# A change to a kernel

A Trainium2 kernel in raw Bass. Each change is traced through the code before it is run; then its result is given, and at the end why.

## The inputs

From the reference program:

~~~python
D_MODEL = 2048
BATCH = 1
SEQ = 256
DEPTH = 2
CHUNK = 64
Q_BLOCK = 128
D_DIFF = D_MODEL // 2
DIFF_HEAD_DIM = 128
DIFF_QK_HALF = DIFF_HEAD_DIM // 2
N_DIFF_HEADS = D_DIFF // DIFF_HEAD_DIM
DIFF_SCALE = 1.0 / math.sqrt(DIFF_QK_HALF)
D_POOL = D_MODEL // 4
POOL_WINDOWS = (2, 4, 8, 16)
N_POOL_GROUPS = len(POOL_WINDOWS)
POOL_GROUP = D_POOL // N_POOL_GROUPS
CONV_CH = D_MODEL // 4
CONV_K = 31
D_IN = 3 * D_DIFF + D_POOL + 2 * CONV_CH
D_MIX = D_DIFF + D_POOL + CONV_CH
D_FF = ((8 * D_MODEL // 3 + 127) // 128) * 128
FFN_CONV_K = 3
RMS_EPS = 1e-6
LN_EPS = 1e-5
kernel_name = "hybrid_diffattn_pool_conformer_convffn"
_drawn_inputs = setup_inputs
def setup_inputs(seed: int = 0) -> dict:
    key = jax.random.key(seed)
    ks = jax.random.split(key, 24)
    f32 = jnp.float32
    nrm = lambda k, shape, scale: jax.random.normal(k, shape, f32) * scale
    L = DEPTH
    return {
        "x": jax.random.normal(ks[0], (BATCH, SEQ, D_MODEL), f32),
        "norm_mix": 1.0 + nrm(ks[1], (L, D_MODEL), 0.05),
        "w_in": nrm(ks[2], (L, D_MODEL, D_IN), D_MODEL ** -0.5),
        "lam_q1": nrm(ks[3], (L, DIFF_QK_HALF), 0.1),
        "lam_k1": nrm(ks[4], (L, DIFF_QK_HALF), 0.1),
        "lam_q2": nrm(ks[5], (L, DIFF_QK_HALF), 0.1),
        "lam_k2": nrm(ks[6], (L, DIFF_QK_HALF), 0.1),
        "diff_head_gain": 1.0 + nrm(ks[7], (L, N_DIFF_HEADS, DIFF_HEAD_DIM), 0.05),
        "pool_w": nrm(ks[8], (L, N_POOL_GROUPS, POOL_GROUP, POOL_GROUP), POOL_GROUP ** -0.5),
        "pool_scale": 1.0 + nrm(ks[9], (L, D_POOL), 0.1),
        "conv_dw_w": nrm(ks[10], (L, CONV_K, CONV_CH), CONV_K ** -0.5),
        "conv_dw_b": nrm(ks[11], (L, CONV_CH), 0.02),
        "conv_ln_g": 1.0 + nrm(ks[12], (L, CONV_CH), 0.05),
        "conv_ln_b": nrm(ks[13], (L, CONV_CH), 0.02),
        "conv_pw_w": nrm(ks[14], (L, CONV_CH, CONV_CH), CONV_CH ** -0.5),
        "conv_pw_b": nrm(ks[15], (L, CONV_CH), 0.02),
        "w_out": nrm(ks[16], (L, D_MIX, D_MODEL), D_MIX ** -0.5),
        "norm_ffn": 1.0 + nrm(ks[17], (L, D_MODEL), 0.05),
        "w_ffn_in": nrm(ks[18], (L, D_MODEL, 2 * D_FF), D_MODEL ** -0.5),
        "ffn_conv_w": nrm(ks[19], (L, FFN_CONV_K, D_FF), FFN_CONV_K ** -0.5),
        "ffn_conv_b": nrm(ks[20], (L, D_FF), 0.02),
        "w_ffn_out": nrm(ks[21], (L, D_FF, D_MODEL), D_FF ** -0.5),
        "final_norm": 1.0 + nrm(ks[22], (D_MODEL,), 0.05),
    }
def setup_inputs(seed=0):
    import zlib
    import numpy as np
    out = dict(_drawn_inputs(seed))
    spreads = {}
    factors = {'conv_dw_b': 3.396, 'conv_ln_b': 7.193, 'conv_pw_b': 4.502, 'ffn_conv_b': 4.652}
    for name, (base, spread) in spreads.items():
        noise = np.random.default_rng([zlib.crc32(name.encode()), seed]).standard_normal(out[name].shape)
        drawn = base * np.exp(spread * noise) if base else spread * noise
        out[name] = __import__('jax').numpy.asarray(drawn.astype(out[name].dtype))
    for name, factor in factors.items():
        out[name] = (out[name] * factor).astype(out[name].dtype)
    return out
~~~

## The kernel

This version passes the check below. Parts that the changes do not touch are left out, as marked.

~~~python
import math
LAYERS = 2
DM = 2048
S = 256
P = 128
KC = DM // P
NH = 8
HALF = 64
CHUNK = 64
FF = 5504
FC = FF // P
POOL_WINDOWS = (2, 4, 8, 16)
CONV_K = 31
PAD = CONV_K - 1
NT = 4
RING = 4
PB = 8
PIECE = PB * P
A_COLS = (3584, 4096, 2048, 0, 1024, 512, 1536, 2560, 3072)
CV, CG, V0, Q0, K0, Q1, K1, V1, PO = range(9)
A_TILES = (4, 4, 2, 4, 4, 4, 4, 2, 4)
A_BANKS = ((0, 1, 2, 3), (0, 1, 2, 3), (0, 1)) + ((2, 3, 0, 1),) * 4 + ((2, 3), (0, 1, 2, 3))
B_CHUNKS = (12, 13, 14, 15, 0, 1, 2, 3, 8, 9, 10, 11, 4, 5, 6, 7)
CJ = FC // NT
CR = FC - CJ * NT
DP = (FC + 1) // 2
A0 = 0
B0 = A0 + 9 * 8
C0 = B0 + 4 * 8
CT = C0 + CJ * 16
D0 = CT + 12
# ... lines 32 to 37 stand in the diff
TD = TT + 2 * NT
TILES = TD + 16
CREDIT = 8
P_NF, P_NN, P_HG, P_PS, P_DW = 0, 16, 32, 40, 44
P_DB = P_DW + 4 * CONV_K
P_LG, P_LB, P_PB = P_DB + 4, P_DB + 8, P_DB + 12
P_FF = P_DB + 16
P_LI = P_FF + 4 * FC
# ... lines 46 to 56 left out
def group_ends():
    ends = [(g * 8 + 7, TA[g] + A_TILES[g] - 1) for g in range(9)]
# ... lines 59 to 63 left out
    return ends
ENDS = dict(group_ends())
SLOT_INCS = PIECES - len(ENDS)
def slot_count(idx):
# ... lines 68 to 74 stand in the diff
    from concourse import mybir
    from contextlib import ExitStack
    f32, f32r = mybir.dt.float32, mybir.dt.float32r
    ALU, ACT, AX = mybir.AluOpType, mybir.ActivationFunctionType, mybir.AxisListType
    ctx = ExitStack()
    with ctx:
        def sb(name, shape, dt=f32, where=ctx):
            return where.enter_context(nc.sbuf_tensor(name, shape, dt))
        def sem(name):
            return ctx.enter_context(nc.semaphore(name))
        x = sb("x", [P, KC, S])
        xg = sb("xg", [P, KC, 2 * S], f32r)
        raw = sb("raw", [P, RING, PIECE])
        whi = sb("whi", [P, RING, PIECE], f32r)
        wlo = sb("wlo", [P, RING, PIECE], f32r)
# ... lines 90 to 94 left out
        rstd = sb("rstd", [P, S + 2])
        ssq = sb("ssq", [P, S])
        win1 = sb("win1", [P, 2, PAD + S])
        sq = sb("sq", [P, 2, S])
        half = sb("half", [P, NT, S])
        gt = sb("gt", [P, NT, S + 2])
        y = sb("y", [P, NT, S])
        with ExitStack() as mixers:
            mix = sb("mix", [P, KC, 2 * S], f32r, mixers)
            qT = sb("qT", [P, NH, S], f32, mixers)
            kT = sb("kT", [P, NH, S], f32, mixers)
            v = sb("v", [P, 2, NH * P], f32, mixers)
            glu = sb("glu", [P, NT, PAD + S], f32, mixers)
# ... lines 108 to 114 left out
            win0 = sb("win0", [P, 2, PAD + S], f32, mixers)
# ... lines 116 to 121 left out
        hidden = sb("hidden", [P, FC, 2 * S], f32r)
        ps = [ctx.enter_context(nc.psum_tensor(f"bank{b}", [P, 512], f32)) for b in range(8)]
        S0, S1, AT = ps[4], ps[5], ps[6]
        OUT = AT[:, 0:S]
        MISC = ps[7][:, 0:S]
        POOLED = [ps[4][:, 0:S], ps[5][:, 0:S], MISC, ps[6][:, 0:S]]
# ... lines 128 to 135 left out
        acc_done = sem("acc_done")
        evacuated = sem("evacuated")
# ... lines 138 to 148 left out
        half_landed, half_hi = sem("half_landed"), sem("half_hi")
        lam_loaded = sem("lam_loaded")
        lam_dots = sem("lam_dots")
        lam_exp = sem("lam_exp")
# ... lines 153 to 159 stand in the diff
        pconv_done = sem("pconv_done")
        presummed = sem("presummed")
        lnsum_done = sem("lnsum_done")
        mean_ready = sem("mean_ready")
        centred = sem("centred")
        squared = sem("squared")
        lnsq_done = sem("lnsq_done")
        lnstd_ready = sem("lnstd_ready")
        normed = sem("normed")
        swish_ready = sem("swish_ready")
# ... lines 170 to 176 stand in the diff
        exp_ready = sem("exp_ready")
        norms_ready = sem("norms_ready")
        first_map = sem("first_map")
        att_ready = sem("att_ready")
# ... lines 181 to 183 left out
        head_copied = sem("head_copied")
        head_sq = sem("head_sq")
        head_rms = sem("head_rms")
        head_scaled = sem("head_scaled")
# ... lines 188 to 194 stand in the diff
        mixp_ready = sem("mixp_ready")
        gate_ready = sem("gate_ready")
        tap_ready = sem("tap_ready")
# ... lines 198 to 201 left out
        hidden_ready = sem("hidden_ready")
        prescaled = sem("prescaled")
        final_scaled, pool_scaled = sem("final_scaled"), sem("pool_scaled")
# ... lines 205 to 212 stand in the diff
        class Steps:
            def __init__(self, eng, s):
                self.eng, self.sem, self.base, self.n = eng, s, 0, 0
            def rebase(self, base):
                self.base, self.n = base, 0
            def step(self, ins):
                ins.then_inc(self.sem, 1)
                self.n += 1
# ... lines 221 to 224 left out
        def _(sp):
            sp.dma_start(par[:, P_NN:P_NN + KC], params[LAYERS][:, 0:KC]).then_inc(gain_loaded, 16)
            first_loads = ((0, 2), (2, 2), (4, 4))
            for s, (c, n) in enumerate(first_loads):
# ... lines 229 to 246 left out
            for q, (c, n) in enumerate(STORES):
# ... lines 248 to 255 left out
        def _(act):
            def gain_hi(c, gains):
                nc.scalar.activation(xg[:, c, 0:S], x[:, c, :], ACT.Copy,
                                     scale=par[:, gains + c:gains + c + 1]).then_inc(xhi_ready, 1)
# ... lines 260 to 263 left out
            for c in range(FIRST_X):
# ... lines 265 to 267 left out
                if c in (1, 3):
                    s, first = c // 2, 0
                    if s == 0:
                        first = PIECE // 2
                        act.wait_ge(half_landed, 16)
                        nc.scalar.activation(whi[:, 0, 0:first], raw[:, 0, 0:first], ACT.Copy).then_inc(half_hi, 1)
                    act.wait_ge(raw_landed[s], 16)
                    nc.scalar.activation(whi[:, s, first:], raw[:, s, first:], ACT.Copy).then_inc(hi_ready, 1)
            act.dma_start(con[:], consts).then_inc(consts_loaded, 16)
            with act.Fori(0, LAYERS) as l:
                def hi(idx, rel, count=None):
# ... lines 279 to 281 left out
                    if isinstance(idx, int):
# ... lines 283 to 285 left out
                        elif old in ENDS:
                            act.wait_ge(acc_done, l * TILES + ENDS[old] + 1)
                        else:
                            act.wait_ge(slot_free, l * SLOT_INCS + slot_count(old))
                    elif count[0] == "tile":
                        act.wait_ge(acc_done, count[1])
                    else:
                        act.wait_ge(slot_free, count[1])
                    nc.scalar.activation(whi[:, s, :], raw[:, s, :], ACT.Copy).then_inc(hi_ready, 1)
                def halves(tile, banks):
# ... lines 296 to 308 stand in the diff
                        act.wait_ge(evacuated, l * TILES + tile + i + 1 + CREDIT)
                        gain_hi(c, gains)
                def rms(n):
                    act.wait_ge(stat_done, l * 2 + n + 1)
                    w = S + 2 if n == 0 else S
                    nc.scalar.activation(rstd[:, 0:w], ps[4][:, 0:w], ACT.Sqrt, bias=eps[:, 0:1],
                                         scale=1.0 / DM).then_inc(rms_ready, 1)
                hooks = {}
                def at(idx, fn, *args):
                    hooks.setdefault(idx, []).append((fn, args))
# ... lines 319 to 323 left out
                def load_params():
                    act.wait_ge(evacuated, l * TILES + CREDIT)
                    act.wait_ge(xg_ready, l * 32 + KC)
# ... lines 327 to 335 left out
                        .then_inc(poolw_landed, 16)
                def lam_exps():
                    act.wait_ge(params_loaded, (l + 1) * 16)
# ... lines 339 to 345 stand in the diff
                    nc.scalar.activation(y[:, 0, :], MISC, ACT.Copy, scale=1.0 / (4 * P)).then_inc(mean_ready, 1)
                def ln_square():
                    act.wait_ge(centred, l + 1)
                    nc.scalar.activation(y[:], gt[:, :, 0:S], ACT.Square).then_inc(squared, 1)
                def ln_std():
                    act.wait_ge(lnsq_done, l + 1)
                    nc.scalar.activation(y[:, 0, :], MISC, ACT.Sqrt, bias=eps[:, 1:2],
                                         scale=1.0 / (4 * P)).then_inc(lnstd_ready, 1)
                def swish():
                    act.wait_ge(normed, l + 1)
                    for i in range(4):
                        nc.scalar.activation(gt[:, i, 0:S], gt[:, i, 0:S], ACT.Silu, bias=par[:, P_LB + i:P_LB + i + 1],
                                             scale=par[:, P_LG + i:P_LG + i + 1]).then_inc(swish_ready, 1)
# ... lines 359 to 369 left out
                def scale_first(h):
# ... lines 371 to 373 left out
                    for b in range(2):
                        nc.scalar.activation(att[:, b * P:P + 2 * P * b], E[:, h % 2, 0, b * P:P + 2 * P * b], ACT.Copy,
                                             scale=rs[:, h, 2 * b:2 * b + 1]).then_inc(first_map, 1)
# ... lines 377 to 388 left out
                def heads_rms(q):
                    act.wait_ge(head_sq, l * 16 + 8 * q + 8)
                    nc.scalar.activation(hr[:, 4 * q:4 * q + 4, :], hs[:, 4 * q:4 * q + 4, :], ACT.Sqrt,
                                         bias=eps[:, 0:1], scale=1.0 / P).then_inc(head_rms, 1)
                def head_hi(h, region):
                    act.wait_ge(headT_done, l * NH + h + 1)
                    nc.scalar.activation(mix[:, h, 0:S], region, ACT.Copy,
                                         scale=par[:, P_HG + h:P_HG + h + 1]).then_inc(hhi_ready, 1)
                def pool_hi(*tiles):
                    for i in tiles:
                        act.wait_ge(pool_done, l * 4 + i + 1)
                        nc.scalar.activation(mix[:, 8 + i, 0:S], POOLED[i], ACT.Copy,
                                             scale=par[:, P_PS + i:P_PS + i + 1]).then_inc(phi_ready, 1)
                def gate_halves(j, tile, nt):
                    if isinstance(j, int) and j == 0:
                        act.wait_ge(evacuated, l * TILES + TC + CREDIT)
                    else:
                        act.wait_ge(hidden_ready, l * FFG + j)
                    halves(tile, range(nt))
                def gate_taps(j, nt):
                    act.wait_ge(gate_ready, l * FFG + j + 1)
                    for i in range(nt):
                        col = P_FF + (j * NT + i) * 4
                        nc.scalar.activation(y[:, i, :], gt[:, i, 2:S + 2], ACT.Identity,
                                             bias=par[:, bass.ds(col + 3, 1)],
                                             scale=par[:, bass.ds(col + 2, 1)]).then_inc(tap_ready, 1)
                def gate_silu(j, nt):
                    act.wait_ge(taps_done, l * FC + j * NT + nt)
                    nc.scalar.activation(y[:, 0:nt, :], y[:, 0:nt, :], ACT.Silu).then_inc(silu_ready, 1)
                def up_halves(j, tile, nt):
                    act.wait_ge(evacuated, l * TILES + tile + CREDIT)
                    halves(tile, [4 + i for i in range(nt)])
                def hidden_hi(j, nt):
                    act.wait_ge(hid_ready, l * FFG + j + 1)
                    nc.scalar.activation(hidden[:, bass.ds(j * NT, nt), 0:S], half[:, 0:nt, :],
# ... lines 424 to 442 left out
                at(LN_AT + 11, swish)
                for h in range(4):
                    at(68 + 2 * h, head_hi, h, MISC)
# ... lines 446 to 454 stand in the diff
                def pair_hooks(put, j, c, tile, ng, nt):
                    put(c + ng + 2, gate_halves, j, tile, nt)
                    put(c + ng + 3, gate_taps, j, nt)
# ... lines 458 to 464 left out
                act.wait_ge(evacuated, l * TILES + CREDIT - 3)
                hi(2, 2)
                act.wait_ge(evacuated, l * TILES + CREDIT)
# ... lines 468 to 472 left out
                for i in range(NT):
                    act.wait_ge(evacuated, l * TILES + CREDIT - 3 + i)
                    square(i)
                run(4, 5)
                for c in range(12, KC):
                    gain_hi(c, P_NN)
                run(5, C0 + 21)
                with act.Fori(1, CJ) as j:
                    own = {}
                    pair_hooks(lambda k, *f: own.setdefault(k, []).append(f), j, 0, j * 8 + TC, 8, NT)
                    for rel in range(5, 21):
                        old = C0 + rel - RING
                        count = (("tile", l * TILES + j * 8 + ENDS[old] + 1) if old in ENDS else
# ... lines 486 to 493 left out
            for i in range(NT):
                act.wait_ge(evacuated, LAYERS * TILES + CREDIT - 3 + i)
                square(i)
            act.wait_ge(stat_done, 2 * LAYERS + 1)
            nc.scalar.activation(rstd[:, 0:S], ps[0][:, 0:S], ACT.Sqrt, bias=eps[:, 0:1],
                                 scale=1.0 / DM).then_inc(rms_ready, 1)
            act.wait_ge(ssq_part, LAYERS + 1)
            act.wait_ge(xg_ready, 32 * LAYERS + POOL_CHUNKS)
            for c in range(POOL_CHUNKS):
                nc.scalar.activation(x[:, c, :], x[:, c, :], ACT.Copy,
                                     scale=par[:, P_NN + c:P_NN + c + 1]).then_inc(prescaled, 1)
        @block.vector
        def _(dve):
            st = Steps(dve, dve_step)
            step, settle = st.step, st.settle
            step(nc.vector.memset(eps[:, 0:1], 1e-6))
            step(nc.vector.memset(eps[:, 1:2], 1e-5))
            nc.vector.memset(credit[:, 1:2], 0.0).then_inc(evacuated, CREDIT)
            def gain_lo(c, gains, count):
                dve.wait_ge(xhi_ready, count)
                nc.vector.scalar_tensor_tensor(out=xg[:, c, S:2 * S], in0=x[:, c, :],
                                               scalar=par[:, gains + c:gains + c + 1], in1=xg[:, c, 0:S],
                                               op0=ALU.mult, op1=ALU.subtract).then_inc(xg_ready, 1)
            dve.wait_ge(gain_loaded, 16)
            for c in range(FIRST_X):
                gain_lo(c, P_NN, c + 1)
                if c in (1, 3):
                    s, first = c // 2, 0
                    if s == 0:
                        first = PIECE // 2
                        dve.wait_ge(half_hi, 1)
                        nc.vector.tensor_tensor(wlo[:, 0, 0:first], raw[:, 0, 0:first], whi[:, 0, 0:first], ALU.subtract)
                    dve.wait_ge(hi_ready, s + 1)
                    nc.vector.tensor_tensor(wlo[:, s, first:], raw[:, s, first:], whi[:, s, first:],
                                            ALU.subtract).then_inc(lo_ready, 1)
            START = st.n
            with dve.Fori(0, LAYERS) as l:
                st.rebase(l * DVE_STEPS + START)
                def lo(idx, rel):
                    s = rel % RING
                    dve.wait_ge(hi_ready, l * PIECES + idx + 1)
                    nc.vector.tensor_tensor(wlo[:, s, :], raw[:, s, :], whi[:, s, :], ALU.subtract).then_inc(lo_ready, 1)
                def add_halves(tile, banks, dst, h0):
                    for i, b in enumerate(banks):
                        dve.wait_ge(half_ready, l * HALVES + h0 + i + 1)
                        nc.vector.tensor_tensor(dst[i], ps[b][:, 0:S], half[:, i, :], ALU.add) \
                            .then_inc(evacuated, 1 if i < len(banks) - 1 else NT - i)
# ... lines 541 to 558 stand in the diff
                    nc.vector.tensor_tensor(glu[:, :, PAD:], glu[:, :, PAD:], half[:], ALU.mult).then_inc(glu_ready, 1)
                taps = [(k, i) for k in range(CONV_K) for i in range(2)]
                def conv(a, b):
                    for n in range(a, min(b, len(taps))):
                        k, i = taps[n]
                        w = par[:, P_DW + i * CONV_K + k:P_DW + i * CONV_K + k + 1]
                        if k == 0:
                            if n == 0:
                                dve.wait_ge(glu_ready, l + 1)
                            step(nc.vector.tensor_scalar(gt[:, i, 0:S], glu[:, i, 0:S], w,
                                                         par[:, P_DB + i:P_DB + i + 1], ALU.mult, ALU.add))
                            continue
                        settle(1 - (i if k == CONV_K - 1 else 0))
                        ins = nc.vector.scalar_tensor_tensor(out=gt[:, i, 0:S], in0=glu[:, i, k:k + S], scalar=w,
                                                             in1=gt[:, i, 0:S], op0=ALU.mult, op1=ALU.add)
                        if k == CONV_K - 1:
                            ins.then_inc(conv_done, 1)
                        else:
                            step(ins)
# ... lines 578 to 581 left out
                def ln_scale():
                    dve.wait_ge(lnstd_ready, l + 1)
                    step(nc.vector.reciprocal(y[:, 1, :], y[:, 0, :]))
                    settle()
                    nc.vector.tensor_tensor(gt[:, :, 0:S], gt[:, :, 0:S], y[:, 1:2, :].to_broadcast([P, NT, S]),
                                            ALU.mult).then_inc(normed, 1)
# ... lines 588 to 592 left out
                def evac_v(g):
                    hd = 0 if g == V0 else 4 * P
                    for t in range(2):
                        dve.wait_ge(acc_done, l * TILES + TA[g] + t + 1)
                        nc.vector.tensor_scalar(v[:, t, hd:hd + 4 * P], ps[A_BANKS[g][t]][:], rstd[:, S + t:S + t + 1], None,
# ... lines 598 to 607 stand in the diff
                    step(nc.vector.memset(nmx[:, h, :], 0.0))
                    for b in range(2):
                        for m, bank in enumerate((S0, S1)):
                            sl = slice(b * P, P + 2 * P * b)
                            step(nc.vector.tensor_tensor_reduce(
                                out=E[:, h % 2, m, sl], in0=bank[:, sl], in1=bias[:, h % 2, P * (1 - b):S], scale=1.0,
                                scalar=-3.0e38, op0=ALU.add, op1=ALU.max, accum_out=mx[:, h, 2 * b + m:2 * b + m + 1]))
                    settle()
                    nc.vector.tensor_scalar(nmx[:, h, :], mx[:, h, :], -1.0, None, ALU.mult).then_inc(max_ready, 1)
                def inverse_sums(h):
                    dve.wait_ge(exp_ready, l * 32 + 4 * h + 4)
                    step(nc.vector.reciprocal(rs[:, h, :], sm[:, h, :]))
                    settle()
                    r2 = rs[:, h, :].rearrange("p (b m) -> p b m", m=2)[:, :, 1]
                    nc.vector.tensor_scalar(r2, r2, par[:, P_LAM:P_LAM + 1], None, ALU.mult).then_inc(norms_ready, 1)
                def combine(h):
                    for b in range(2):
                        dve.wait_ge(first_map, l * 16 + 2 * h + b + 1)
                        sl = slice(b * P, P + 2 * P * b)
                        nc.vector.scalar_tensor_tensor(out=att[:, sl], in0=E[:, h % 2, 1, sl],
                                                       scalar=rs[:, h, 2 * b + 1:2 * b + 2], in1=att[:, sl],
                                                       op0=ALU.mult, op1=ALU.add).then_inc(att_ready, 1)
                def copy_head(h):
                    dve.wait_ge(head_done, l * NH + h + 1)
                    nc.vector.tensor_copy(qT[:, h, :], OUT).then_inc(head_copied, 1)
                def scale_heads(q):
                    dve.wait_ge(head_rms, l * 2 + q + 1)
                    step(nc.vector.reciprocal(hr[:, 4 * q:4 * q + 4, :], hr[:, 4 * q:4 * q + 4, :]))
                    settle()
                    dve.wait_ge(head_copied, l * NH + 4 * q + 4)
                    for h in range(4 * q, 4 * q + 4):
                        for b in range(2):
                            o = qT[:, h, b * P:b * P + P]
                            nc.vector.tensor_scalar(o, o, hr[:, h, b:b + 1], None, ALU.mult).then_inc(head_scaled, 1)
                def head_lo(h, region):
                    dve.wait_ge(hhi_ready, l * NH + h + 1)
                    nc.vector.scalar_tensor_tensor(out=mix[:, h, S:2 * S], in0=region,
# ... lines 645 to 653 stand in the diff
                sums4 = yw[:, 2 * W:3 * W]
                def windows():
                    step(nc.vector.tensor_tensor(sums2[:, :, 1:W], glu[:, 0:2, 1:W], glu[:, 0:2, 0:W - 1], ALU.add))
                    settle()
                    step(nc.vector.tensor_tensor(sums4[:, 3:W], sums2[:, 1, 3:W], sums2[:, 1, 1:W - 2], ALU.add))
                    settle()
                def pooled(*pairs):
                    if pairs[0][0] == 2:
                        dve.wait_ge(windowed, l + 1)
                    for i, src in pairs:
                        step(nc.vector.tensor_tensor(half[:, i, 0:16], src[:, PAD:PAD + 16],
                                                     con[:, K_IC + 16 * i:K_IC + 16 * i + 16], ALU.mult))
                        nc.vector.scalar_tensor_tensor(out=half[:, i, 16:S], in0=src[:, PAD + 16:W],
                                                       scalar=1.0 / POOL_WINDOWS[i], in1=glu[:, i, PAD + 16:W],
                                                       op0=ALU.mult, op1=ALU.subtract).then_inc(pooled_ready, 1)
                    settle()
                    i = pairs[0][0]
                    nc.vector.tensor_tensor(half[:, i:i + 2, 0:16], half[:, i:i + 2, 0:16], glu[:, i:i + 2, PAD:PAD + 16],
                                            ALU.subtract).then_inc(pooled_ready, 1)
                def pool_lo(*tiles):
                    for i in tiles:
                        dve.wait_ge(phi_ready, l * 4 + i + 1)
                        nc.vector.scalar_tensor_tensor(out=mix[:, 8 + i, S:2 * S], in0=POOLED[i],
                                                       scalar=par[:, P_PS + i:P_PS + i + 1], in1=mix[:, 8 + i, 0:S],
                                                       op0=ALU.mult, op1=ALU.subtract).then_inc(mixp_ready, 1)
                def lam_products():
                    dve.wait_ge(lam_loaded, (l + 1) * 16)
                    for m in range(2):
                        step(nc.vector.tensor_tensor(lam_prod[:, 64 * m:64 * m + 64], lam_in[:, 128 * m:128 * m + 64],
                                                     lam_in[:, 128 * m + 64:128 * m + 128], ALU.mult))
# ... lines 684 to 686 left out
                def lam_and_gains():
                    dve.wait_ge(lam_exp, l + 1)
                    dve.wait_ge(params_loaded, (l + 1) * 16)
                    step(nc.vector.tensor_tensor(par[:, P_LAM:P_LAM + 1], sm[:, 0, 1:2], sm[:, 0, 0:1], ALU.subtract))
                    step(nc.vector.tensor_scalar(par[:, P_HG:P_HG + NH], par[:, P_HG:P_HG + NH],
                                                 par[:, P_LI + 1:P_LI + 2], None, ALU.mult))
                    settle()
                    step(nc.vector.tensor_tensor(par[:, P_LAM:P_LAM + 1], par[:, P_LAM:P_LAM + 1],
                                                 par[:, P_LI:P_LI + 1], ALU.add))
                    settle()
                def inverse_rms(n):
                    dve.wait_ge(rms_ready, l * 2 + n + 1)
                    w = S + 2 if n == 0 else S
                    nc.vector.reciprocal(rstd[:, 0:w], rstd[:, 0:w]).then_inc(rstd_ready, 1)
                    dve.wait_ge(rstd_ready, l * 2 + n + 1)
                def residual_sums(g, tile, banks):
                    for i, b in enumerate(banks):
                        dve.wait_ge(acc_done, l * TILES + tile + i + 1)
                        step(nc.vector.tensor_tensor(half[:, i, :], ps[b][:, 0:S], x[:, 4 * g + i, :], ALU.add))
                    for i, b in enumerate(banks):
                        settle(3 - i)
                        nc.vector.tensor_tensor(x[:, 4 * g + i, :], ps[b][:, S:2 * S], half[:, i, :],
                                                ALU.add).then_inc(evacuated, 1)
                def residual(g, tile, first, gains, banks):
                    residual_sums(g, tile, banks)
# ... lines 712 to 715 left out
                def gate_sums(j, tile, h0, nt):
                    add_halves(tile, range(nt), [gt[:, i, 2:] for i in range(nt)], h0)
                    nc.vector.tensor_tensor(gt[:, 0:nt, 2:], gt[:, 0:nt, 2:], rbc(nt), ALU.mult).then_inc(gate_ready, 1)
                def gate_taps(j, nt):
                    for k in (1, 0):
                        for i in range(nt):
                            col = P_FF + (j * NT + i) * 4 + k
                            if k:
                                dve.wait_ge(tap_ready, l * FC + j * NT + i + 1)
                            else:
                                settle(nt - 1 - i)
                            ins = nc.vector.scalar_tensor_tensor(out=y[:, i, :], in0=gt[:, i, k:k + S],
# ... lines 728 to 749 left out
                def at(idx, fn, *args):
                    hooks.setdefault(idx, []).append((fn, args))
# ... lines 752 to 812 left out
                before = st.n
# ... lines 814 to 828 left out
            nc.vector.reciprocal(rstd[:, 0:S], rstd[:, 0:S]).then_inc(rstd_ready, 1)
            dve.wait_ge(rstd_ready, 2 * LAYERS + 1)
            for c in range(POOL_CHUNKS, KC):
                nc.vector.scalar_tensor_tensor(out=x[:, c, :], in0=x[:, c, :], scalar=par[:, P_NN + c:P_NN + c + 1],
                                               in1=rstd[:, 0:S], op0=ALU.mult, op1=ALU.mult).then_inc(final_scaled, 1)
        @block.gpsimd
        def _(pool):
            st = Steps(pool, pool_step)
            step, settle = st.step, st.settle
# ... lines 838 to 842 left out
            def square_sum(chunks, done, wait):
                for c in range(chunks):
                    wait(c)
                    dst = ssq[:] if c == 0 else sq[:, c % 2, :]
                    step(nc.gpsimd.tensor_tensor(dst, x[:, c, :], x[:, c, :], ALU.mult))
                    settle()
                    if 0 < c < chunks - 1:
                        step(nc.gpsimd.tensor_tensor(ssq[:], ssq[:], sq[:, c % 2, :], ALU.add))
# ... lines 851 to 859 left out
            with pool.Fori(0, LAYERS) as l:
# ... lines 861 to 863 left out
                step(nc.gpsimd.tensor_tensor(sq[:], y[:, 0:2, :], y[:, 2:4, :], ALU.add))
                settle()
                step(nc.gpsimd.tensor_tensor(ssq[:], ssq[:], sq[:, 0, :], ALU.add))
                settle()
                nc.gpsimd.tensor_tensor(ssq[:], ssq[:], sq[:, 1, :], ALU.add).then_inc(ssq_ready, 1)
                def head_bias(h):
                    if h >= 2:
                        pool.wait_ge(max_ready, l * NH + h - 1)
                    else:
                        pool.wait_ge(acc_done, l * TILES + 1)
                    hold_waits()
                    nc.gpsimd.tensor_scalar(bias[:, h % 2, :], negdist, 2.0 ** (-8.0 * (h + 1) / NH), None,
                                            ALU.mult).then_inc(bias_ready, 1)
# ... lines 877 to 879 left out
                pool.wait_ge(glu_ready, l + 1)
                for k in range(CONV_K):
                    w = par[:, P_DW + 2 * CONV_K + k:P_DW + 3 * CONV_K + k + 1:CONV_K]
                    step(nc.gpsimd.tensor_tensor(sq[:], glu[:, 2:4, k:k + S], w[:, :, None].to_broadcast([P, 2, S]),
                                                 ALU.mult))
                    settle()
                    acc = gt[:, 2:4, 0:S] if k else par[:, P_DB + 2:P_DB + 4][:, :, None].to_broadcast([P, 2, S])
                    ins = nc.gpsimd.tensor_tensor(gt[:, 2:4, 0:S], sq[:], acc, ALU.add)
                    if k < CONV_K - 1:
                        step(ins)
# ... lines 890 to 896 left out
                step(nc.gpsimd.tensor_tensor(sq[:], gt[:, 0:2, 0:S], gt[:, 2:4, 0:S], ALU.add))
# ... lines 898 to 902 left out
                pool.wait_ge(squared, l + 1)
                step(nc.gpsimd.tensor_tensor(sq[:], y[:, 0:2, :], y[:, 2:4, :], ALU.add))
                settle()
# ... lines 906 to 912 stand in the diff
                step(nc.gpsimd.tensor_tensor(win1[:, :, 3:W], win0[:, :, 3:W], win0[:, :, 1:W - 2], ALU.add))
                settle()
                step(nc.gpsimd.tensor_tensor(win0[:, :, 7:W], win1[:, :, 7:W], win1[:, :, 3:W - 4], ALU.add))
# ... lines 916 to 918 left out
                square_sum(KC, ssq_ready, lambda c: pool.wait_ge(evacuated, l * TILES + TB + c + 1 + CREDIT))
                pool.wait_ge(ssq_ready, l * 2 + 2)
                pool.wait_ge(stat_done, l * 2 + 2)
                square_sum(12, ssq_part, lambda c: pool.wait_ge(evacuated, l * TILES + TD + c + 1 + CREDIT))
                SEEN["pool"] = st.n
            pool.wait_ge(prescaled, POOL_CHUNKS)
            pool.wait_ge(rstd_ready, 2 * LAYERS + 1)
            nc.gpsimd.tensor_tensor(x[:, 0:POOL_CHUNKS, :], x[:, 0:POOL_CHUNKS, :],
                                    rstd[:, None, 0:S].to_broadcast([P, POOL_CHUNKS, S]), ALU.mult).then_inc(pool_scaled, 1)
# ... lines 928 to 933 stand in the diff
                                            start=False, stop=last)
                hooks = {}
                def at(idx, fn, *args):
# ... lines 937 to 943 stand in the diff
                    npieces = -(-len(blocks) // PB)
                    for p in range(npieces):
                        s = (rel0 + p) % RING
                        arrived(piece0 + p)
                        mine = blocks[PB * p:PB * p + PB]
                        order = list(enumerate(mine))
                        if nt == NT and (p == npieces - 1 or p == 0 and not ready):
                            order.sort(key=lambda o: o[1][::-1])
                        for blk, (k, i) in order:
                            if i == 0 and ready:
# ... lines 954 to 960 stand in the diff
                                last.then_inc(slot_free, 1)
                        if hook:
                            for fn, args in hooks.get(piece0 + p, ()):
                                fn(*args)
                def v_group(piece0, tile, free, banks):
                    for p in range(8):
                        s = (piece0 + p) % RING
                        arrived(piece0 + p)
# ... lines 969 to 971 left out
                        for n, (kk, t) in enumerate(order):
                            k, bank = 2 * p + kk, ps[banks[t]][:]
                            if k == 0:
                                pe.wait_ge(evacuated, l * TILES + free[t] + CREDIT)
                            xh = xg[:, k, t * P:t * P + P]
                            xl = xg[:, k, S + t * P:S + t * P + P]
                            wh = whi[:, s, kk * 512:kk * 512 + 512]
                            wl = wlo[:, s, kk * 512:kk * 512 + 512]
                            nc.tensor.matmul(bank, xh, wh, start=k == 0, stop=False)
                            nc.tensor.matmul(bank, xh, wl, start=False, stop=False)
                            last = nc.tensor.matmul(bank, xl, wh, start=False, stop=k == KC - 1)
                            if k == KC - 1:
                                last.then_inc(acc_done, 1)
                            elif n == 3:
                                last.then_inc(slot_free, 1)
                        for fn, args in hooks.get(piece0 + p, ()):
                            fn(*args)
                def mm(out, lhsT, rhs, first=True, last=True):
                    return nc.tensor.matmul(out, lhsT, rhs, start=first, stop=last)
                def stats(n):
                    pe.wait_ge(consts_loaded, 16)
                    pe.wait_ge(ssq_ready, l * 2 + n + 1)
                    pe.wait_ge(evacuated, l * TILES + (TC if n else 0) + CREDIT)
                    last = mm(ps[4][:, 0:S], ones, ssq[:])
                    if n == 0:
                        mm(ps[4][:, S:S + 1], ssq[:, 0:P], ones[:, 0:1])
                        last = mm(ps[4][:, S + 1:S + 2], ssq[:, P:S], ones[:, 0:1])
                    last.then_inc(stat_done, 1)
# ... lines 1000 to 1005 left out
                def pointwise(d):
# ... lines 1007 to 1009 left out
                    else:
                        pe.wait_ge(mixc_ready, l * 4 + d)
                    for c in range(4):
# ... lines 1013 to 1019 stand in the diff
                        pe.wait_ge(max_ready, l * NH + h)
                    for b in range(2):
                        for m, bank in enumerate((S0, S1)):
                            rows = slice(HALF * m, HALF * m + HALF)
                            last = mm(bank[:, b * P:P + 2 * P * b], qT[rows, h, b * P:b * P + P],
                                      kT[rows, h, 0:P * (b + 1)])
                    last.then_inc(scores_done, 1)
                def transpose_att(h):
# ... lines 1028 to 1030 left out
                    for n in range(3):
                        last = nc.tensor.transpose(AT[:, n * P:n * P + P], att[:, n * P:n * P + P], ident)
                    last.then_inc(attT_done, 1)
                def values(h):
                    pe.wait_ge(attT_ready, l * NH + h + 1)
                    if h in (0, 4):
                        pe.wait_ge(evacuated, l * TILES + TA[V0 if h == 0 else V1] + 2 + CREDIT)
                    hd = slice(h * P, h * P + P)
# ... lines 1039 to 1041 left out
                def transpose_head(h, region):
# ... lines 1043 to 1049 left out
                    for b in range(2):
                        last = nc.tensor.transpose(region[:, b * P:b * P + P], qT[:, h, b * P:b * P + P], ident)
                    last.then_inc(headT_done, 1)
                def pool_products(*tiles):
                    pe.wait_ge(poolw_landed, (l + 1) * 16)
                    for i in tiles:
# ... lines 1056 to 1062 left out
                        mm(POOLED[i], poolw_sb[:, i, :], half[:, i, :]).then_inc(pool_done, 1)
# ... lines 1064 to 1076 left out
                    at(65 + 2 * h, transpose_head, h, MISC)
                    at(76 + h // 2, transpose_head, 4 + h, HEADS[h])
                at(C0 + 5, stats, 1)
                def x_moving(k):
# ... lines 1081 to 1095 stand in the diff
                        pe.wait_ge(mixc_ready, l * 4 + c - 12 + 1)
                    elif c < 8:
                        pe.wait_ge(mixh_ready, l * NH + c + 1)
                    else:
                        pe.wait_ge(mixp_ready, l * 4 + c - 8 + 1)
                for g in range(4):
                    tile = TB + 4 * g
                    free = [TA[PO] + i + 1 if g == 0 else 0 if g == 1 else tile + i + 1 - 8 for i in range(4)]
                    group(B0 + 8 * g, tile, free, [4 * (g % 2) + i for i in range(4)], KC,
                          lambda k: mix[:, B_CHUNKS[k], :], mix_ready if g == 0 else None)
                group(C0, TC, [TC + i + 1 - 8 for i in range(4)], range(4), KC, x_moving,
                      x_from(1))
                pe.wait_ge(rstd_ready, l * 2 + 2)
                group(C0 + 8, TC + 4, [TC + 4 + i + 1 - 8 for i in range(4)], range(4, 8), KC, x_moving)
                with pe.Fori(1, CJ) as j:
                    for u in range(2):
                        tile = TC + 4 * u
                        group(j * 16 + C0 + 8 * u, 0, [j * 8 + (tile + i + 1 - 8) for i in range(4)],
                              range(4 * u, 4 * u + 4), KC, x_moving, rel0=C0 + 8 * u, hook=False)
                for u in range(2):
                    group(CT + 6 * u, 0, [TT - 8 + 4 * u + i + 1 for i in range(CR)], range(4 * u, 4 * u + CR),
                          KC, x_moving)
                with pe.Fori(0, 2) as d:
                    for u in range(2):
                        tile = TD + 4 * u
                        group(d * (2 * DP) + D0 + DP * u, 0, [d * 8 + (tile + i + 1 - 8) for i in range(4)],
                              range(4 * u, 4 * u + 4), FC, lambda k: hidden[:, k, :],
                              (lambda k: pe.wait_ge(hidden_ready, l * FFG + k // NT + 1) if k % NT == 0 else None)
                              if u == 0 else None, rel0=D0 + DP * u, hook=False)
            pe.wait_ge(ssq_part, LAYERS + 1)
            pe.wait_ge(evacuated, LAYERS * TILES - NT + CREDIT)
            mm(ps[0][:, 0:S], ones, ssq[:], True, False)
            for i in range(NT):
                pe.wait_ge(end_squared, 4 * LAYERS + i + 1)
                last = mm(ps[0][:, 0:S], ones, y[:, i, :], False, i == NT - 1)
            last.then_inc(stat_done, 1)
    assert SEEN == STEPS, SEEN
def lay_out(a):
    import numpy as np
    f = np.float32
    xT = np.ascontiguousarray(a["x"][0].T.reshape(KC, P, S).transpose(1, 0, 2))
    def blocks(w, cols, chunks):
        nt = cols[1] // P
        n = len(chunks) * nt
        out = np.zeros((-(-n // PB), PB, P, P), f)
        b = w.reshape(-1, P, w.shape[1])[chunks][:, :, cols[0]:cols[0] + cols[1]]
# ... lines 1142 to 1144 left out
    for l in range(LAYERS):
        every = list(range(KC))
# ... lines 1147 to 1154 left out
        for g in range(4):
            stream.append(blocks(a["w_ffn_out"][l], (512 * g, 512), list(range(FC))))
# ... lines 1157 to 1200 left out
~~~

## The check

Each version is built for the chip and then run in the instruction-level simulator with its race detector on. The run must end, and the outputs must be finite and agree with the reference within bounds. A version can fail by a data race, a semaphore race, a deadlock, NaN or inf, wrong values, a read of memory that it has not written, or a refusal by the build. The simulator fills memory that was never written with NaN and refuses most reads of bytes that still belong to an earlier tile.

## Change 1, to the kernel above

~~~diff
--- before.py
+++ after.py
@@ -32,6 +32,7 @@
 PIECES = D0 + 4 * DP
 assert PIECES % RING == 0
 TA = [sum(A_TILES[:g]) for g in range(9)]
+A_HALF = tuple(slice(S * (g % 2), S * (g % 2) + S) for g in range(9))
 TB = sum(A_TILES)
 TC = TB + 16
 TT = TC + CJ * 8
@@ -68,7 +69,7 @@
     return idx + 1 - sum(1 for e in ENDS if e <= idx)
 def lam_init(l):
     return 0.8 - 0.6 * math.exp(-0.3 * l)
-STEPS = {"dve": 211, "loop": 5, "pool": 128}
+STEPS = {"dve": 210, "loop": 5, "pool": 128}
 SEEN = {}
 def program(nc, xT, wstream, params, lamv, consts, poolw, pww, outT):
     import concourse.bass as bass
@@ -153,7 +154,6 @@
         consts_loaded, gain_loaded = sem("consts_loaded"), sem("gain_loaded")
         x_loaded = [sem(f"x_loaded{s}") for s in range(5)]
         pointwise_landed, poolw_landed = sem("pointwise_landed"), sem("poolw_landed")
-        gate_scaled = sem("gate_scaled")
         gated = sem("gated")
         glu_ready = sem("glu_ready")
         conv_done = sem("conv_done")
@@ -170,7 +170,6 @@
         pw_done = sem("pw_done")
         chi_ready = sem("chi_ready")
         mixc_ready = sem("mixc_ready")
-        qkv_ready = sem("qkv_ready")
         bias_ready = sem("bias_ready")
         scores_done = sem("scores_done")
         max_ready = sem("max_ready")
@@ -188,7 +187,6 @@
         headT_done = sem("headT_done")
         hhi_ready = sem("hhi_ready")
         mixh_ready = sem("mixh_ready")
-        pool_in = sem("pool_in")
         pooled_ready = sem("pooled_ready")
         pool_done = sem("pool_done")
         phi_ready = sem("phi_ready")
@@ -205,8 +203,8 @@
         dve_step = sem("dve_step")
         pool_step = sem("pool_step")
         stored = [sem(f"stored{q}") for q in range(7)]
-        HALVES = 28 + 2 * FC
-        HC = 28
+        HALVES = 2 * FC
+        HC = 0
         DVE_STEPS, DVE_LOOP = STEPS["dve"], STEPS["loop"]
         POOL_STEPS = STEPS["pool"]
         FFG = CJ + 1
@@ -296,13 +294,6 @@
                     for i, b in enumerate(banks):
                         act.wait_ge(acc_done, l * TILES + tile + i + 1)
                         nc.scalar.activation(half[:, i, :], ps[b][:, S:2 * S], ACT.Copy).then_inc(half_ready, 1)
-                def halves_a(g):
-                    before = {CV: None, CG: TA[CG], Q0: None, K0: TA[K0], Q1: TA[Q1], K1: TA[K1], PO: TA[K1] + 4}[g]
-                    if before:
-                        act.wait_ge(evacuated, l * TILES + before + CREDIT)
-                    if g == Q0:
-                        act.wait_ge(glu_ready, l + 1)
-                    halves(TA[g], A_BANKS[g])
                 def residual_hi(g, tile, gains):
                     for i in range(NT):
                         c = 4 * g + i
@@ -339,7 +330,7 @@
                     act.wait_ge(lam_dots, l + 1)
                     nc.scalar.activation(sm[:, 0, 0:2], mx[:, 0, 0:2], ACT.Exp).then_inc(lam_exp, 1)
                 def sigmoid():
-                    act.wait_ge(gate_scaled, l + 1)
+                    act.wait_ge(evacuated, l * TILES + TA[CG] + NT + CREDIT)
                     nc.scalar.activation(half[:], half[:], ACT.Sigmoid).then_inc(gated, 1)
                 def ln_mean():
                     act.wait_ge(lnsum_done, l + 1)
@@ -446,9 +437,6 @@
                     at(79 + h // 2, head_hi, 4 + h, HEADS[h])
                 at(77, pool_hi, 0, 1)
                 at(78, pool_hi, 2, 3)
-                for g in range(9):
-                    if g not in (V0, V1):
-                        at(8 * g + 9, halves_a, g)
                 for g in range(4):
                     at(B0 + 8 * g + 10, residual_hi, g, TB + 4 * g, P_NF)
                 at(C0 + 8, rms, 1)
@@ -541,18 +529,20 @@
                     dve.wait_ge(evacuated, l * TILES + tile + NT + CREDIT)
                 def rbc(nt):
                     return rstd[:, None, 0:S].to_broadcast([P, nt, S])
-                H0 = {CV: 0, CG: 4, Q0: 8, K0: 12, Q1: 16, K1: 20, PO: 24}
+                def scale_tiles(g, dst, scale=1.0):
+                    for i, b in enumerate(A_BANKS[g]):
+                        dve.wait_ge(acc_done, l * TILES + TA[g] + i + 1)
+                        nc.vector.scalar_tensor_tensor(out=dst[i], in0=ps[b][:, A_HALF[g]], scalar=scale,
+                                                       in1=rstd[:, 0:S], op0=ALU.mult, op1=ALU.mult) \
+                            .then_inc(evacuated, 1)
+                    dve.wait_ge(evacuated, l * TILES + TA[g] + NT + CREDIT)
                 def evac_c(g):
                     dst = [glu[:, i, PAD:] for i in range(NT)] if g == CV else [half[:, i, :] for i in range(NT)]
                     if g == CV:
                         dve.wait_ge(acc_done, l * TILES + 1)
                         step(nc.vector.memset(glu[:, :, 0:PAD], 0.0))
                         dve.wait_ge(rstd_ready, l * 2 + 1)
-                    add_halves(TA[g], A_BANKS[g], dst, H0[g])
-                    if g == CV:
-                        step(nc.vector.tensor_tensor(glu[:, :, PAD:], glu[:, :, PAD:], rbc(NT), ALU.mult))
-                    else:
-                        nc.vector.tensor_tensor(half[:], half[:], rbc(NT), ALU.mult).then_inc(gate_scaled, 1)
+                    scale_tiles(g, dst)
                 def make_glu():
                     dve.wait_ge(gated, l + 1)
                     settle()
@@ -598,10 +588,7 @@
                                                 ALU.mult).then_inc(evacuated, 1)
                 def evac_qk(g):
                     t, h = (qT, kT)[g in (K0, K1)], (0 if g in (Q0, K0) else 4)
-                    add_halves(TA[g], A_BANKS[g], [t[:, h + i, :] for i in range(NT)], H0[g])
-                    scale = HALF ** -0.5 if t is qT else 1.0
-                    nc.vector.scalar_tensor_tensor(out=t[:, h:h + 4, :], in0=t[:, h:h + 4, :], scalar=scale,
-                                                   in1=rbc(NT), op0=ALU.mult, op1=ALU.mult).then_inc(qkv_ready, 1)
+                    scale_tiles(g, [t[:, h + i, :] for i in range(NT)], HALF ** -0.5 if t is qT else 1.0)
                 def maxes(h):
                     dve.wait_ge(bias_ready, l * NH + h + 1)
                     dve.wait_ge(scores_done, l * NH + h + 1)
@@ -645,9 +632,7 @@
                                                    scalar=par[:, P_HG + h:P_HG + h + 1], in1=mix[:, h, 0:S],
                                                    op0=ALU.mult, op1=ALU.subtract).then_inc(mixh_ready, 1)
                 def evac_pool():
-                    add_halves(TA[PO], A_BANKS[PO], [glu[:, i, PAD:] for i in range(NT)], H0[PO])
-                    nc.vector.tensor_tensor(glu[:, :, PAD:], glu[:, :, PAD:], rbc(NT), ALU.mult).then_inc(pool_in, 1)
-                    dve.wait_ge(pool_in, l + 1)
+                    scale_tiles(PO, [glu[:, i, PAD:] for i in range(NT)])
                 W = PAD + S
                 yw = y[:].rearrange("p a b -> p (a b)")
                 sums2 = yw[:, 0:2 * W].rearrange("p (i w) -> p i w", i=2)
@@ -906,7 +891,7 @@
                 nc.gpsimd.tensor_tensor(sq[:, 0, :], sq[:, 0, :], sq[:, 1, :], ALU.add).then_inc(presummed, 1)
                 head_bias(6)
                 head_bias(7)
-                pool.wait_ge(pool_in, l + 1)
+                pool.wait_ge(evacuated, l * TILES + TA[PO] + NT + CREDIT)
                 W = PAD + S
                 step(nc.gpsimd.tensor_tensor(win0[:, :, 1:W], glu[:, 2:4, 1:W], glu[:, 2:4, 0:W - 1], ALU.add))
                 settle()
@@ -928,6 +913,11 @@
         @block.tensor
         def _(pe):
             with pe.Fori(0, LAYERS) as l:
+                def narrow_block(out, s, blk, mov, first, last):
+                    wh, wl = whi[:, s, blk * P:blk * P + P], wlo[:, s, blk * P:blk * P + P]
+                    nc.tensor.matmul(out, wh, mov[:, 0:S], start=first, stop=False)
+                    nc.tensor.matmul(out, wh, mov[:, S:2 * S], start=False, stop=False)
+                    return nc.tensor.matmul(out, wl, mov[:, 0:S], start=False, stop=last)
                 def tile_block(bank, s, blk, mov, first, last):
                     nc.tensor.matmul(ps[bank][:], whi[:, s, blk * P:blk * P + P], mov, start=first, stop=False)
                     return nc.tensor.matmul(ps[bank][:, 0:S], wlo[:, s, blk * P:blk * P + P], mov[:, 0:S],
@@ -937,7 +927,7 @@
                     hooks.setdefault(idx, []).append((fn, args))
                 def arrived(idx, j=None):
                     pe.wait_ge(lo_ready, l * PIECES + idx + 1)
-                def group(piece0, tile, free, banks, nk, moving, ready=None, rel0=None, hook=True):
+                def group(piece0, tile, free, banks, nk, moving, ready=None, rel0=None, hook=True, cols=None):
                     nt = len(banks)
                     rel0 = piece0 if rel0 is None else rel0
                     blocks = [(k, i) for k in range(nk) for i in range(nt)]
@@ -954,7 +944,10 @@
                                 ready(k)
                             if k == 0:
                                 pe.wait_ge(evacuated, l * TILES + free[i] + CREDIT)
-                            last = tile_block(banks[i], s, blk, moving(k), k == 0, k == nk - 1)
+                            if cols:
+                                last = narrow_block(ps[banks[i]][:, cols], s, blk, moving(k), k == 0, k == nk - 1)
+                            else:
+                                last = tile_block(banks[i], s, blk, moving(k), k == 0, k == nk - 1)
                             if k == nk - 1:
                                 last.then_inc(acc_done, 1 if i < nt - 1 else NT - i)
                             elif blk == order[-1][0]:
@@ -1013,7 +1006,7 @@
                         last = mm(MISC, pw_sb[:, c, d * P:d * P + P], gt[:, c, 0:S], c == 0, c == 3)
                     last.then_inc(pw_done, 1)
                 def scores(h):
-                    pe.wait_ge(qkv_ready, l * 4 + (2 if h < 4 else 4))
+                    pe.wait_ge(evacuated, l * TILES + TA[K0 if h < 4 else K1] + NT + CREDIT)
                     if h == 0:
                         pe.wait_ge(rstd_ready, l * 2 + 1)
                     else:
@@ -1081,15 +1074,17 @@
                     return xg[:, k, :]
                 def x_from(n):
                     return lambda k: pe.wait_ge(xg_ready, l * 32 + 16 * n + k + 1)
-                last_tile = {b: b - 8 + 1 for b in range(4)}
+                last_tile = {(b, h): b - 8 + 1 for b in range(4) for h in range(2)}
                 for g in range(9):
-                    free = [last_tile[b] for b in A_BANKS[g]]
+                    halves = (0, 1) if g in (V0, V1) else (g % 2,)
+                    free = [max(last_tile[b, h] for h in halves) for b in A_BANKS[g]]
                     if g in (V0, V1):
                         v_group(8 * g, TA[g], free, A_BANKS[g])
                     else:
-                        group(8 * g, TA[g], free, A_BANKS[g], KC, x_moving, x_from(0) if g == 0 else None)
+                        group(8 * g, TA[g], free, A_BANKS[g], KC, x_moving, x_from(0) if g == 0 else None, cols=A_HALF[g])
                     for i, b in enumerate(A_BANKS[g]):
-                        last_tile[b] = TA[g] + i + 1
+                        for h in halves:
+                            last_tile[b, h] = TA[g] + i + 1
                 def mix_ready(k):
                     c = B_CHUNKS[k]
                     if c >= 12:
~~~

### Trace

1. Hunks in order.
 - `A_HALF`: column slice per A group, 0:256 for even g and 256:512 for odd g.
 - `STEPS["dve"]` goes from 211 to 210.
 - Semaphores `gate_scaled`, `qkv_ready` and `pool_in` are removed.
 - `HALVES` loses 28 and `HC` becomes 0.
 - ACT `halves_a` and its hooks are removed; `sigmoid` waits on `evacuated`.
 - DVE `scale_tiles` is new; `evac_c`, `evac_qk` and `evac_pool` use it on `glu`, `half`, `qT`, `kT`.
 - GpSimd waits on `evacuated` instead of `pool_in`.
 - PE gets `narrow_block` and `cols`; `scores` waits on `evacuated`.
 - `last_tile` is keyed by (bank, half) instead of bank.

2. Step count. Does 210 agree? The only removed `step(...)` is the `rbc` multiply in `evac_c` for CV. The `memset` remains a step, and the removed `gate_scaled`, `pool_in` and `qkv_ready` instructions were plain `then_inc`. So 211 - 1 = 210, as the constant says.

3. Half counts. Seven groups of four tiles made 28 `half_ready` increments per layer. All seven lost their `halves` calls, and `H0` went with them. The FFN keeps 2 * 43 = 86, so `HALVES = 2 * FC` and `HC = 0` agree.

4. `evacuated` counts. `scale_tiles` adds 1 per tile, four per group; `add_halves` with four banks added 1, 1, 1, then NT - 3 = 1. The totals per group match. The closing wait is `l * TILES + TA[g] + NT + CREDIT`, which for CV in layer 0 is 0 + 4 + 8 = 12: credit plus four tiles. All increments come from DVE. The count is consistent.

5. Replaced waits.
 - `sigmoid` reads `half` at TA[CG] + 4, after all four CG writes.
 - `scores` waits on K0 or K1 plus 4; Q0 precedes K0 in the count, so both `qT` and `kT` are written.
 - GpSimd at TA[PO] + 4 sees all four `glu` tiles.
 - `make_glu` on DVE reads `glu` after the CV closing wait, and its `settle()` covers the pad memset.

 Each reader has its wait.

6. Arithmetic. `narrow_block` adds wh·hi, wh·lo and wl·hi into one [128, 256] region. Earlier, columns 0:256 held wh·hi + wl·hi, columns 256:512 held wh·lo, and the two were added. The sum is the same up to rounding. `rstd` is applied once per tile with the scale, and q keeps HALF ** -0.5. `scale_tiles` has one PSUM tensor input, `in0`, and an SBUF `in1`, a legal pair on VectorE. `rstd` is gated by `rstd_ready` in the CV call, the earliest user.

7. Does `start` destroy the other half? The Trainium skill's PSUM page says a first matmul clears written bits over the whole 2 KiB bank on the quadrants written, but leaves the data. CG starts in bank 0 after every CV matmul has been issued, and matmuls start and complete in program order. No accumulation is open in the cleared half, and within a group each tile has its own bank. Finished CV data stays readable. No wrong sum arises.

8. Bank reuse between halves, by numbers. Before, `last_tile[b]` made a group wait for the preceding tile in the same bank. Now it starts at `b - 8 + 1` for both halves.
 - g = 0, CV, half 0, banks 0..3: `free` = -7, -6, -5, -4. Afterwards entries (b, 0) become 1..4.
 - g = 1, CG, half 1, banks 0..3: `free` is again -7..-4, because (b, 1) was not touched. In layer 0 bank 0 the wait is `evacuated >= -7 + 8 = 1`, met by the credit of 8.
 - g = 2, V0, banks 0 and 1, both halves: TA[V0] = 8; free is max(1, 5) = 5 and 6. CG is evacuated first.
 - g = 3, Q0, half 1, banks 2, 3, 0, 1: free is 7, 8, 9, 10, behind CG and V0.
 - g = 4, K0, half 0, banks 2, 3, 0, 1: TA[K0] = 14. For banks 2 and 3, (b, 0) is still CV's: free 3 and 4. Q0's tiles 10 and 11 in half 1 of those banks are not awaited. For banks 0 and 1 it is V0's 9 and 10, so Q0's tiles 12 and 13 are not awaited either.
 - g = 5 and 6, Q1 and K1: again only the group two back is awaited.
 - g = 8, PO, half 0: banks 2 and 3 wait for V1's tiles; banks 0 and 1 wait for K1's tiles (half 0), the last users there.

9. What runs against what? CV tile 0 finishes and `acc_done` reaches 1. DVE then reads `ps[0][:, 0:256]` in `scale_tiles(CV)`, after `rstd_ready`. PE goes on to CG and issues `nc.tensor.matmul(out, wh, ...)` with `out = ps[0][:, 256:512]`. Is any wait between them? The CG bank wait is met by credit. `arrived(8)` waits on `lo_ready`, incremented after the weight split of piece 8, which concerns `raw`, `whi` and `wlo`, not the read of `ps[0]`. The DVE hook order that places `lo` against `evac_c` is in lines left out, so an incidental order through `lo_ready` cannot be shown for CV and CG.

10. Do disjoint columns make it safe? No. The PSUM page states that two engines on one bank and the same 32-partition quadrant at once raise a collision even at disjoint columns, and that the hardware does not arbitrate; reads come back wrong. Both accesses cover 128 partitions, so all four quadrants coincide. The rule is to guard by bank × quadrant, while the new key guards by bank and column half.

11. Can incidental ordering save every pair? K0 in bank 2 against Q0 tile 10 has the same form: only CV's count 3 is awaited, while DVE may still be reading half 1. The same holds for Q1 against K0 and K1 against Q1. A saving order would need an `lo` for the first piece of each next group placed after that group's evacuation. Evacuation needs the preceding group's last pieces multiplied, and the ring of four lets splits run ahead; within the four tile reads the next group's first pieces may already be prepared. The split halves exist to allow this overlap. Nothing printed orders these accesses.

12. Remaining places. Layer 1 initial waits: CG bank b needs TILES + b + 1, which is D tile TILES - 8 + b, the last user of bank b, so the layer crossing is covered. `half` between CG and the later `pooled` writes stays on DVE after `make_glu`. No shape or size grows.

13. Weighing. Counts, sums and the replaced waits hold. The fault is the per-half key: PE writes one half of banks 0..3 while DVE reads the other half, with no semaphore between them, in CG, K0, Q1 and K1. This should be reported as a PSUM bank conflict before any value is compared. The remaining doubt is the unseen hook order.

Verdict before the run: it fails with a data race (chance of passing: 30 in 100).

### Result

The version failed with a data race.

~~~text
PsumBankConflict: PSUM bank conflict (core 0): DVE READ(bank0) and the earlier PE WRITE(bank0) both use PSUM bank 0, partitions 0-31, and nothing orders them: the earlier instruction is PE instruction #197 and engine DVE is only synchronized with PE instructions through #177.
Prior Instruction I-5784 :  PE Matmult out=[dt.float32@bank0_set+256:[[512, 128], [1, 256]]] in=[dt.float32r@xg_set+256:[[8192, 128], [1, 256]], dt.float32r@whi_set:[[4096, 128], [1, 128]]] start_tensor_calc=False stop_tensor_calc=False tile_size=(128, 128) tile_position=(0, 0) 
Current Instruction I-2325 : DVE TensorScalarPtr wait:S[acc_done]>=R[DVE_tmp_2319] out=[dt.float32@glu_set+30:[[1144, 128], [1, 256]]] in=[dt.float32@bank0_set:[[512, 128], [1, 256]], 1, dt.float32@rstd_set:[[258, 128], [1, 256]]] op0=AluOpType.mult reverse0=False op1=AluOpType.mult reverse1=False apply_transpose=False is_tensor_scalar_addr=False is_scalar_tensor_tensor=True is_tensor_tensor_scan=False negate_second_output=False  update:S[evacuated]++1
~~~

## Trying a fix

Step 9 found this pair: PE #197 is CG's matmul into bank0 columns 256:512, and the DVE read of bank0 columns 0:256 into `glu` is CV's `scale_tiles`. The repair must order whole banks; step 11's K0, Q1 and K1 need it too.

~~~diff
--- before.py
+++ after.py
@@ -1077,5 +1077,5 @@
                 last_tile = {(b, h): b - 8 + 1 for b in range(4) for h in range(2)}
                 for g in range(9):
-                    halves = (0, 1) if g in (V0, V1) else (g % 2,)
+                    halves = (0, 1)
                     free = [max(last_tile[b, h] for h in halves) for b in A_BANKS[g]]
                     if g in (V0, V1):
~~~

Every group now waits for the last tile in each bank, whichever half held it: CG for counts 1 to 4, K0 for Q0's 11 to 14. These are the waits of the passing version, and DVE's evacuation hooks kept their places, so no deadlock should follow. Narrow sums, direct evacuation and alternating columns remain. The remaining risk is a race formerly covered by ACT's removed `halves_a` waits, which the first fault may hide. Chance of passing: 87 in 100.

The patched version passed the check.

The pass confirms that waiting on both column halves orders the whole bank, and the check finds no race left in the patched version; it was not run on a chip. The argument in the try against a deadlock rests on DVE's evacuation hooks, whose lines are left out because the changes do not touch them. The patch cures the fault and adds no order beyond the bank. It gives up the overlap of one half's matmuls with the other half's read, so `A_HALF` still alternates columns without need. Keying `last_tile` by bank alone would give the same waits.

## Why change 1 failed

The rule that decides the case is the message's, and the Trainium skill's PSUM page states it too: two engines must not use one bank and 32-partition quadrant at once, even at disjoint columns. Before the change, `last_tile[b]` carried that order, because CG's first matmul in a bank waited until CV's tile there had been evacuated.

A chip is open to harm: the skill page reports a `PSUM_COLLISION` error and wrong read data when the accesses meet in time.

The trace in hindsight. The forecast was right, and by the cause reported. Step 8 found the credit-met wait for CG, step 9 paired it with the CV read, and step 10 supplied the bank rule.

The later pairs that step 11 lists hold in the failing version's `free`: K0 waits for the counts 3, 4, 9 and 10 from CV and V0, Q1 for Q0's 11 to 14, and K1 for K0's 15 to 18, so none of them waits for the group just before it.

Steps 9 and 11 left a doubt over the unseen hook order. The first result settles it for CV and CG; the later pairs were not run to a report, and the patched version orders them with the same line.

To carry over. When a change packs two tiles into column halves of one PSUM bank, check that the new matmuls are still ordered against every access of another engine to that bank in the same 32-partition quadrants, since disjoint columns do not separate two engines.
